# A change to a kernel

A Trainium2 kernel in raw Bass. Each change is traced through the code before it is run; then its result is given, and at the end why.

## The inputs

From the reference program:

~~~python
D_MODEL = 1024
BATCH = 1
SEQ = 1024
DEPTH = 2
DEC_BATCH = 8
DEC_SEQ = 1
PAST_LEN = 4096
PAGE_SIZE = 128
HEAD_DIM = 64
A_WIDTH = D_MODEL // 2
CONV_W = 3
B_HEADS = (D_MODEL // 2) // HEAD_DIM
B_KV_HEADS = 2
SWA_WINDOW = 128
C_WIDTH = D_MODEL // 2
POOL_WINDOWS = (2, 4, 8, 16)
POOL_GROUPS = len(POOL_WINDOWS)
POOL_GC = C_WIDTH // POOL_GROUPS
POOL_PAD = max(POOL_WINDOWS) - 1
D_HEADS = (D_MODEL // 2) // HEAD_DIM
DIL_PATTERNS = ((128, 1), (512, 4), (2048, 16))
DIL_MAX_WINDOW = max(w for w, _ in DIL_PATTERNS)
MEM_LEN = 256
CA_HEADS = 4
CA_HEAD_DIM = D_MODEL // CA_HEADS
FFN_HIDDEN = -(-8 * D_MODEL // (3 * 256)) * 256
N_EVEN = (DEPTH + 1) // 2
N_ODD = DEPTH // 2
EVEN_IN = 3 * A_WIDTH + (B_HEADS + 2 * B_KV_HEADS) * HEAD_DIM
EVEN_SPLITS = (A_WIDTH, 2 * A_WIDTH, 3 * A_WIDTH, 3 * A_WIDTH + B_HEADS * HEAD_DIM,
               3 * A_WIDTH + (B_HEADS + B_KV_HEADS) * HEAD_DIM)
EVEN_MIX = A_WIDTH + B_HEADS * HEAD_DIM
RMS_EPS = 1e-6
~~~

The reference program's inputs, by name, type and shape:

~~~text
x_prompt: float32 [1, 1024, 1024]
x_sample: float32 [8, 1, 1024]
mem_prompt: float32 [1, 256, 1024]
cache_conv: float32 [1, 8, 2, 512]
cache_swa_k: float32 [1, 8, 128, 2, 64]
cache_swa_v: float32 [1, 8, 128, 2, 64]
state_pool: float32 [1, 8, 15, 512]
cache_dil_k: float32 [1, 8, 2048, 8, 64]
cache_dil_v: float32 [1, 8, 2048, 8, 64]
cache_mem_k: float32 [2, 8, 256, 4, 256]
cache_mem_v: float32 [2, 8, 256, 4, 256]
norm_mix: float32 [2, 1024]
norm_ca: float32 [2, 1024]
norm_mem: float32 [2, 1024]
norm_ffn: float32 [2, 1024]
norm_final: float32 [1024]
w_in_even: float32 [1, 1024, 2304]
conv_w: float32 [1, 3, 512]
sinks: float32 [1, 8]
w_out_even: float32 [1, 1024, 1024]
w_in_odd: float32 [1, 1024, 2048]
pool_w: float32 [1, 4, 128, 128]
pool_scale: float32 [1, 512]
w_out_odd: float32 [1, 1024, 1024]
w_ca_q: float32 [2, 1024, 1024]
w_ca_kv: float32 [2, 1024, 2048]
w_ca_o: float32 [2, 1024, 1024]
w_ffn_in: float32 [2, 1024, 5632]
w_ffn_out: float32 [2, 2816, 1024]
~~~

## The kernel

This version passes the check below. Parts that the changes do not touch are left out, as marked.

~~~python
from contextlib import ExitStack
import numpy as np
import concourse.bass as bass
from concourse import mybir
F32 = mybir.dt.float32
F32R = mybir.dt.float32r
ALU = mybir.AluOpType
ACT = mybir.ActivationFunctionType
AX_X = mybir.AxisListType.X
P = 128
D = 1024
SEQ = 1024
# ... lines 13 to 22 left out
HEAD = 64
# ... lines 24 to 31 left out
QB = SEQ // P
# ... lines 33 to 35 left out
JOBS = {"swa": [(qb, (0, 1)) for qb in reversed(range(QB))],
        "mem": [(qb, (0,)) for qb in range(QB)]}
STRIDE = {"swa": 256, "mem": 256}
RING = {"swa": 3, "mem": 2}
BLOCK_ORDER = (0, 1, 2, 3, 4, 5, 6, 7)
CLASSES = 4
FAR = P // CLASSES
PIECES = [(qb, max(0, qb - 1), min(2, qb + 1), FAR * max(0, qb - 1)) for qb in BLOCK_ORDER]
SAMPLE_S = 5
SCORE_ORDER = list(range(SAMPLE_S)) + ["sample"] + list(range(SAMPLE_S, len(PIECES)))
HALVES = [2 if piece[3] else 1 for piece in PIECES] + [1]
P1_WIDTH = [max(P * piece[2] + piece[3] for piece in PIECES[slot::3]) for slot in range(3)]
def halves_until(k):
    return sum(HALVES[:len(PIECES) if k == "sample" else k])
def blocks_of(k, half):
    return range(-(-PIECES[k][3] // P) if half else PIECES[k][2])
def place_in_half(h, half, b):
    return 512 * half + 256 * h + P * b
def source_block(k, h, half, b):
    return P1_WIDTH[k % 3] * h + (0 if half else PIECES[k][3]) + P * b
BIAS_ORDER = SCORE_ORDER
# ... lines 57 to 128 left out
def job_events(n):
    return {e: n for e in ("scored", "peaked", "biased", "exped", "inverted", "normed", "turned", "turned_in",
                           "mixed", "mixed_out")} | {"drawn": 1, "redrawn": 1}
# ... lines 132 to 134 left out
def phases():
# ... lines 136 to 138 left out
    for l in range(2):
        out.append((f"norm_mix{l}", 1, 0, PER_NORM | ({} if l else {"mix_inverted": 3, "mix_spread": 3})))
        if l == 0:
            out.append(("kv0", 1, 2, {"v_turned": 1, "v_ready": 1}))
            out.append(("att0", PAIRS, 4, job_events(len(JOBS["swa"]) + 1)
                        | {"q_spread": 1, "sunk": len(JOBS["swa"]) + 1}))
        else:
            out.append(("pool1", 1, 4, {"delta_ready": 4, "pooled": 12, "pooled_out": 12}))
            out.append(("att1pre", 1, 1, {}))
            n = len(PIECES)
            for i in range(PAIRS):
# ... lines 150 to 156 stand in the diff
        out.append((f"norm_ca{l}", 1, 0, PER_NORM | MEM_NORM))
        out.append((f"crosspre{l}", 1, 1, {}))
        for h in range(CA_HEADS):
            out.append((f"cross{l}_{h}", 1, 6 if h < CA_HEADS - 1 else 5,
                        job_events(len(JOBS["mem"]) + 1) | {"q_spread": 1, "v_turned": 1, "v_ready": 1}))
        out.append((f"casplit{l}", 1, 0, {"hi_ready": 12, "lo_ready": 12}))
        out.append((f"caout{l}", 4, 2, {"squared": 6, "added": 6}))
        out.append((f"norm_ffn{l}", 1, 0, {"zeroed": 1, "summed": 1, "rooted": 1, "rsqrted": 3, "col_inverted": 1, "col_scaled": 1,
# ... lines 165 to 189 left out
CREDIT = {"unit_split": 2, "unit_started": 1, "freed_dve": 6, "peaked": 1, "exped": 1,
          "turned": 1, "mixed_out": 1, "added": 2}
N_UNITS = sum(turns * units for _, turns, units, _ in PHASES)
def at(event, phase, turn=0, k=0):
    base = CREDIT.get(event, 0)
    for name, turns, _, events in PHASES:
        per = events.get(event, 0)
        if name == phase:
            return turn * per + (base + k)
        base += turns * per
    raise KeyError(phase)
# ... lines 201 to 203 left out
def chunk_ready(source):
    def value(t, k):
# ... lines 206 to 210 left out
        return at("lo_ready", source, 0, pieces.index((t, k // 2)) + 1) if k % 2 == 0 else None
# ... lines 212 to 214 left out
def bank_wait(phase, turn, p):
# ... lines 216 to 218 left out
    bank = plan[p][0]
    before = [j for j in range(p - 1, -1, -1) if plan[j][0] == bank]
# ... lines 221 to 223 left out
    done = sum(w == who for _, w in plan[:j + 1])
    total = sum(w == who for _, w in plan)
# ... lines 226 to 266 left out
def key_blocks(kind, job):
    qb = JOBS[kind][job][0]
# ... lines 269 to 291 left out
def program(nc, dram):
    ctx = ExitStack()
    with ctx:
# ... lines 295 to 309 left out
        ident = place("ident", [P, P])
# ... lines 311 to 322 left out
        def over(*items, start=None):
            at_, out = start or region, []
# ... lines 325 to 353 left out
        bias1, inv1 = binv1[:, 0:4], binv1[:, 4:8]
# ... lines 355 to 417 left out
        lin3 = ctx.enter_context(nc.psum_tensor("linear", [P, 4 * 512], F32))
# ... lines 419 to 421 left out
        ps_o = lin3[:, 1536:2048]
# ... lines 423 to 437 left out
        sem = {n: ctx.enter_context(nc.semaphore(n)) for n in names}
# ... lines 439 to 496 left out
        def _(pool):
# ... lines 498 to 503 left out
            def high(out, src):
                pool.tensor_scalar(out, src, 1.0, 0.0, ALU.mult, ALU.add).then_inc(sem["hi_split"], 1)
# ... lines 506 to 594 left out
        def _(pe):
# ... lines 596 to 622 left out
            def begin(phase, t, chunks, hi, lo, slot, u=0):
# ... lines 624 to 626 left out
                if chunks[0] == 0:
# ... lines 628 to 630 left out
                    else:
                        pe.wait_ge(sem["peaked"], at("peaked", f"att1_{PAIRS - 1}", 0, len(PIECES) + 1))
# ... lines 633 to 658 left out
            def turn_values(phase, turn, k, v, n, new):
# ... lines 660 to 663 left out
                pe.transpose(ps_o[0:BATCH_S, 0:P], v[:, SEQ:TOK], ident[:]).then_inc(sem["v_turned"], 1)
            def attention_step(phase, turn, kind, q, k, vnat, vnew, qd, p, pt, ps, ks, vs, drawn, emptied, part=0, slots=None, turn_v=None):
# ... lines 666 to 668 left out
                def step(what, job):
                    s, t = jobs_before + order_s(kind, job), jobs_before + order_t(job, n)
                    if what == "S":
# ... lines 672 to 697 left out
                        else:
                            kb, nb = key_blocks(kind, job)
                            qb, heads = JOBS[kind][job]
# ... lines 701 to 709 left out
                    elif what == "T":
# ... lines 711 to 727 left out
                        mm.then_inc(sem["turned"], 1)
                    elif what == "R":
                        pe.wait_ge(sem["drawn"], at("drawn", phase, turn, part + 1))
# ... lines 731 to 734 left out
                    else:
                        if kind == "mem" and job == 0:
                            pe.wait_ge(sem["v_ready"], at("v_ready", phase, turn, part + 1))
                        pe.wait_ge(sem["turned_in"], at("turned_in", phase, turn, t + 1))
                        if job == n - 1:
                            pe.wait_ge(sem["drawn"], at("drawn", phase, turn, part + 1))
# ... lines 741 to 764 left out
                        else:
                            kb, nb = key_blocks(kind, job)
# ... lines 767 to 772 left out
                        mm.then_inc(sem["mixed"], 1)
# ... lines 774 to 807 left out
            def cross(l):
# ... lines 809 to 814 left out
                pe.matmul(ps_o[:, 0:MEM], ones[:], mem_sum[:], start=True, stop=True).then_inc(sem["mem_summed"], 1)
# ... lines 816 to 881 left out
            def ffn(l):
                def first_pair(ph, source):
                    norm = f"norm_ffn{l}"
                    def bank_free(b, t):
# ... lines 886 to 892 left out
                        elif b in (3, 6, 5):
                            pe.wait_ge(sem["freed_dve"], done + 2 * FIRST_READS.index({3: 1, 6: 0, 5: 3}[b]) + t + 1)
                    for b, part in FIRST_STEPS:
                        name = PRODUCTS[b]
                        if part == 0:
                            pe.wait_ge(sem["block_split"], at("block_split", ph, 0, FIRST_ORDER.index(b) + 1))
                        for t in range(2):
                            if part == 0:
                                bank_free(b, t)
                            for kp in (2 * part, 2 * part + 1):
                                if t == 0:
                                    pe.wait_ge(sem["combo_lo"], at("combo_lo", norm, 0, LO_ORDER.index((kp, name)) + 1))
# ... lines 905 to 924 left out
                def spread_roots(tiles):
                    pe.wait_ge(sem["freed_dve"], at("freed_dve", f"ffnpre{l}", 0, 2 * FIRST_READS.index(4) + 2))
# ... lines 927 to 959 left out
                def down_pair(g, u):
                    ph, y = f"ffndown{l}", y_split[g % 2]
                    for b, name in enumerate(PRODUCTS):
                        pe.wait_ge(sem["block_split"], at("block_split", ph, g, 7 * u + b + 1))
                        for m in range(2):
# ... lines 965 to 967 left out
                            for t in range(2):
                                tokens = slice(PART * t, PART * t + PART)
                                for kp in range(2):
                                    if u == 0 and m == 0 and t == 0:
                                        pe.wait_ge(sem["y_lo"], at("y_lo", ph, g, DOWN_SPLITS.index((name, kp)) + 1))
# ... lines 973 to 1004 left out
                def columns_of(t, squares, start=True, stop=True):
                    for j, o in enumerate(range(0, TILE, P)):
                        m = min(P, TILE - o)
                        mm = pe.matmul(final_columns[t][j][0:m, :], squares[:, o:o + m], ones[:, 0:1], start=start, stop=stop,
                                       skip_group_check=True)
# ... lines 1010 to 1059 left out
            def mix_columns(t):
# ... lines 1061 to 1066 left out
                for j, o in enumerate(range(a, b, P)):
                    m = min(P, b - o)
                    mm = pe.matmul(lin[5][0:m, 3 * j + t:3 * j + t + P], rs[:, o:o + m], ones[:], start=True, stop=True,
                                   skip_group_check=True)
# ... lines 1071 to 1153 left out
            def dilated(i):
# ... lines 1155 to 1157 left out
                def score(k):
                    pe.wait_ge(sem["peaked"], at("peaked", ph, 0, SCORE_ORDER.index(k)))
                    if k == "sample":
# ... lines 1161 to 1165 left out
                        for j, (o, w, a) in enumerate(todo):
                            mm = pe.matmul(o, w, a, start=(j < 4), stop=(j >= len(todo) - 4), skip_group_check=True)
                    else:
                        qb, kb, nb, far = PIECES[k]
                        pe.wait_ge(sem["freed_dve"], at("freed_dve", ph, 0, 3 if i == PAIRS - 1 else 4 if k == 0 else 6))
                        for of, start, end, step_ in (("far", 0, far * CLASSES, CLASSES), ("near", P * kb, P * kb + P * nb, 1)):
                            for h in range(2):
                                for r in range(CLASSES if end > start else 0):
                                    rows, first = slice(HEAD * h, HEAD * h + HEAD), start + (r if of == "far" else 0)
                                    to = 512 * h + (0 if of == "far" else far)
                                    mm = pe.matmul(ps_s[FAR * r:FAR * r + FAR, to:to + (end - start) // step_],
                                                   q1_of[i][rows, P * qb + r:P * qb + P:CLASSES], keys1[i][rows, first:end:step_],
                                                   start=True, stop=True, skip_group_check=True)
                    mm.then_inc(sem["scored"], 1)
                def turn(k):
                    pe.wait_ge(sem["exped"], at("exped", ph, 0, SCORE_ORDER.index(k) + 1))
                    done = halves_until(k)
                    if k == 0 and i < PAIRS - 1:
                        pe.wait_ge(sem["v_ready"], at("v_ready", ph, 0, 1))
                    if k == 0 and i == PAIRS - 1:
                        pe.wait_ge(sem["mixed_out"], at("mixed_out", ph))
                    if k == "sample":
                        pe.wait_ge(sem["normed"], at("normed", ph, 0, 1))
                        pe.wait_ge(sem["turned_in"], at("turned_in", ph, 0, done))
# ... lines 1190 to 1195 stand in the diff
                        for h in range(2):
                            for b in blocks_of(k, half):
# ... lines 1198 to 1208 stand in the diff
                        todo = [(to(b), pt1[:, row(m, b):row(m, b) + 32], vs[:, b, m, :]) for m in range(3) for b in range(BATCH_S)]
                        todo += [(to(b), pt1[0:BATCH_S, row(3, b):row(3, b) + 32], vnew1[:, :]) for b in range(BATCH_S)]
                        for j, (o, w, a) in enumerate(todo):
                            mm = pe.matmul(o, w, a, start=(j < 4), stop=(j >= len(todo) - 4), skip_group_check=True)
                        mm.then_inc(sem["mixed"], 1)
                        return
# ... lines 1215 to 1242 stand in the diff
                        score(k)
                    elif what == "T":
                        turn(k)
                    elif what == "V":
                        mix(k)
                    else:
                        pe.wait_ge(sem["drawn"], at("drawn", ph, 0, 1))
                        for b in range(2):
                            mm = pe.transpose(ps_t[:, P * b:P * b + P], drawn1[:, P * b:P * b + P], ident[:])
# ... lines 1252 to 1254 left out
            for i in range(PAIRS):
# ... lines 1256 to 1288 left out
                else:
                    pe.wait_ge(sem["turned_in"], at("turned_in", ph, 0, HALVES[0]))
# ... lines 1291 to 1310 left out
        def _(act):
            def past_waits():
                act.sem_inc(gate_sem["act"], 1)
            def copy(out, in_, **kw):
                return act.activation(out, in_, ACT.Copy, **kw)
# ... lines 1316 to 1323 left out
            def follow(source, turn, k, n, a, b, sq=None, banks=sq_banks):
# ... lines 1325 to 1332 left out
                if hi is not None:
                    copy(flat(hi[:, n, a:b]), flat(xs), scale=gain).then_inc(sem["hi_ready"], 1)
# ... lines 1335 to 1338 left out
            def high_piece(mix, hi, t, q):
                c, (a, b) = slice(2 * q, 2 * q + 2), TILES[t]
                copy(hi[:, c, a:b], mix[:, c, a:b]).then_inc(sem["hi_ready"], 1)
# ... lines 1342 to 1349 left out
            def values_in(vnat, vnew, phase, turn, k):
                act.wait_ge(sem["v_turned"], at("v_turned", phase, turn, k + 1))
                copy(vnat[:, :, :], ps_t[:, 0:1024].rearrange("p (b d) -> p b d", b=QB))
                copy(vnew[:, :], ps_o[0:BATCH_S, 0:P]).then_inc(sem["v_ready"], 1)
            def attention(phase, turn, kind, mix, chunk, p, pt, ps, drawn, part=0, values=None, store=None, ahead={}, redrawn=True):
                n = len(JOBS[kind])
                before = part * (n + 1)
                scale = 1.0 / 16.0 if kind == "mem" else 1.0 / 8.0
                nkb = {"swa": 1, "mem": 2}[kind]
                wide = 512 if kind == "mem" else 256
                for g, group in enumerate(groups(kind, emptying=True)):
                    if store and g == len(JOBS[kind]):
                        store()
                    for what, job in group:
# ... lines 1364 to 1369 left out
                        if what == "S":
                            act.wait_ge(sem["biased"], at("biased", phase, turn, s + 1))
                            if kind == "mem" and job != "sample" and job >= 2:
                                act.wait_ge(sem["turned"], at("turned", phase, turn, before + job - 1))
                            heads = (0,) if job == "sample" else JOBS[kind][job][1]
                            m = P
                            for u, h in enumerate(heads):
# ... lines 1377 to 1379 left out
                                else:
                                    at_ = STRIDE[kind] * u
# ... lines 1382 to 1393 left out
                        elif what == "T":
                            act.wait_ge(sem["turned"], at("turned", phase, turn, t + 1))
# ... lines 1396 to 1401 left out
                            mm.then_inc(sem["turned_in"], 1)
# ... lines 1403 to 1416 left out
                        elif job == "sample":
                            act.wait_ge(sem["mixed"], at("mixed", phase, turn, t + 1))
                            past_waits()
                            copy(drawn[:, 0:wide], ps_o[:, 0:wide]).then_inc(sem["drawn"], 1)
                        else:
                            act.wait_ge(sem["mixed"], at("mixed", phase, turn, t + 1))
# ... lines 1423 to 1426 left out
                            else:
                                qb, heads = JOBS[kind][job]
# ... lines 1429 to 1432 left out
            def cross(l):
# ... lines 1434 to 1441 left out
                for h in range(CA_HEADS):
# ... lines 1443 to 1449 left out
                    def values_turned():
# ... lines 1451 to 1454 left out
                        copy(vnatc[:, :, :], ps_t[:, 512:1024].rearrange("p (m d) -> p m d", m=2)).then_inc(sem["v_ready"], 1)
# ... lines 1456 to 1471 left out
                def high(kp, *names):
                    for name in names:
                        copy(combination("hi", kp, name), combination("val", kp, name)).then_inc(sem["combo_hi"], 1)
# ... lines 1475 to 1513 left out
                copy(combination("hi", 3, "T1"), hid_val[:, 1, 0:HALF]).then_inc(sem["combo_hi"], 1)
# ... lines 1515 to 1530 left out
            def first_roots(l, ahead):
# ... lines 1532 to 1534 left out
                for t, (a, b) in enumerate(TILES):
                    act.wait_ge(sem["spread_out"], at("spread_out", ph, 0, t + 1))
                    copy(rs[:, a:b], ffn_spread_banks[t][:, 0:TILE]).then_inc(sem["rsqrted"], 1)
            a11, a12, a21, a22 = (w_raw[:, s, 512 * k:512 * k + 512] for s in range(2) for k in range(2))
            block_of = (a11, w_sum[:, 1, :], a12, a21, w_sum[:, 0, :], a22, w_sum[:, 1, :])
            def first_copy(l):
                ph = f"ffnpre{l}"
                for t in range(2):
# ... lines 1543 to 1545 left out
                    copy(gate[:, 1, PART * t:PART * t + PART], lin[FIRST_BANKS[0][t]][:, 0:PART]).then_inc(sem["freed_dve"], 1)
            def first_cast(l, b):
# ... lines 1548 to 1555 left out
                copy(w_hi[:, place_ // 2, 512 * (place_ % 2):512 * (place_ % 2) + 512], block_of[b]).then_inc(sem["hi_cast"], 1)
            def ffn(l):
# ... lines 1558 to 1571 left out
                def hid_high(n):
                    c, half = quarters[n]
                    copy(hid_hi[:, c, half], hid_last[:, c, half]).then_inc(sem["hid_hi"], 1)
# ... lines 1575 to 1581 left out
                def high(g, k):
# ... lines 1583 to 1586 left out
                    copy(y_split[g % 2][:, kp, 0, n, :], y_val[g % 2][:, kp, 1, n, :]).then_inc(sem["y_hi"], 1)
# ... lines 1588 to 1624 left out
                def cast(b, ph, i, m, raw, later=0):
# ... lines 1626 to 1634 left out
                    copy(w_hi[:, b % 4 // 2, 512 * (b % 2):512 * (b % 2) + 512], block).then_inc(sem["hi_cast"], 1)
# ... lines 1636 to 1715 left out
                def gain_of(n):
                    last = slice(*TILES[2])
                    copy(answer[:, n, last], x[:, n, last], scale=gains[:, GAINS.index("final"), n:n + 1]).then_inc(sem["last_gained"], 1)
# ... lines 1719 to 1752 left out
            def high_parts(t):
                a, b = TILES[t]
                for n in range(CH):
# ... lines 1756 to 1759 left out
                    copy(h_hi[:, n, a:b], x[:, n, a:b], scale=gains[:, GAINS.index("mix0"), n:n + 1]).then_inc(sem["hi_ready"], 1)
# ... lines 1761 to 1772 left out
            def mix_rows(t):
                act.wait_ge(sem["mix_spread"], at("mix_spread", "norm_mix0", 0, t + 1))
                copy(rs[:, slice(*TILES[t])], lin[(4, 5, 4)[t]][:, 0:TILE]).then_inc(sem["rsqrted"], 1)
            high_parts(0)
            act.dma_start(x[:, :, TILE * 2:TOK], dram["x"][:, :, TILE * 2:TOK]).then_inc(loads["x2"], 16)
            act.dma_start(ident[:], dram["ident"]).then_inc(loads["consts"], 16)
# ... lines 1779 to 1815 left out
            def out_and_memory(l, mix):
# ... lines 1817 to 1824 left out
                g = GAINS.index(f"mem{l}")
# ... lines 1826 to 1828 left out
                for i in range(4):
                    follow_turn(f"out{l}", i)
                    if i < 2:
# ... lines 1832 to 1835 left out
                        for c in range(4 * i, 4 * i + 4):
                            mm = copy(mem_hi[:, c, :], mem_raw[:, c, :], scale=gains[:, g, c:c + 1])
# ... lines 1838 to 1841 left out
                act.activation(mem_rs[:], ps_o[:, 0:MEM], ACT.Sqrt, bias=eps[:, 0:1], scale=1.0 / D).then_inc(sem["mem_rooted"], 1)
# ... lines 1843 to 1849 left out
            def pool_out(g):
                for t, (a, b) in enumerate(TILES):
                    act.wait_ge(sem["pooled"], at("pooled", "pool1", 0, 3 * g + t + 1))
                    copy(mix1[:, g, a:b], sum_banks[t][:, 0:TILE], scale=pool_gain[:, g:g + 1]
# ... lines 1854 to 1863 left out
            def dilated(i):
                ph = f"att1_{i}"
                def exponential(k):
                    act.wait_ge(sem["biased"], at("biased", ph, 0, BIAS_ORDER.index(k) + 1))
                    if k == "sample":
                        act.activation(ps1[:, :], ps1[:, :], ACT.Exp, scale=1.0 / 8.0, bias=bias[:, 0:1], accum_out=den[:, 0:1]
                                       ).then_inc(sem["exped"], 1)
                        load_slot(i, "dil_v", "v_slot")
                        return
                    _, _, nb, far = PIECES[k]
                    if k >= 2:
                        act.wait_ge(sem["inverted"], at("inverted", ph, 0, BIAS_ORDER.index(k - 2) + 1))
                    for h in range(2):
                        piece = p1[k % 3][:, P1_WIDTH[k % 3] * h:P1_WIDTH[k % 3] * h + far + P * nb]
                        c, d = 2 * (k % 2) + h, 4 * (k % 2) + h
# ... lines 1879 to 1891 stand in the diff
                        act.wait_ge(sem["tile_done"], at("tile_done", ph, 0, 6))
                        high_piece(mix1, h_hi, *SOONER[n])
                    if what == "S":
                        if SCORE_ORDER.index(k):
                            exponential(SCORE_ORDER[SCORE_ORDER.index(k) - 1])
                        if k == (4 if i == PAIRS - 1 else 1):
                            act.wait_ge(values_out, 16 * i + 16)
                            if i:
                                act.wait_ge(sem["mixed"], at("mixed", ph))
                            act.dma_start(vfar1[:, :, :], v_scratch.rearrange("(s j r) d -> j s (r d)", s=2, r=CLASSES)
                                          ).then_inc(loads["vfar"], 16)
                        if k == 5 and i < PAIRS - 1:
                            act.wait_ge(sem["freed_dve"], at("freed_dve", ph, 0, 9))
                            act.dma_start(dram["dil_k_out" if i + 1 == PAIRS - 1 else "dil_v_out"][i + 1], v1[:, :]).then_inc(stored["v"], 16)
                    elif what == "T":
                        done = halves_until(k)
                        if k == "sample":
                            act.wait_ge(sem["mixed"], at("mixed", ph, 0, done))
# ... lines 1910 to 1915 stand in the diff
                            act.wait_ge(sem["mixed"], at("mixed", ph, 0, done + half - 1 if k and HALVES[k - 1] > 1 else done))
                            c = slice(512 * half, 512 * half + 512)
                            out, in_ = (t[:, c].rearrange("p (u n) -> p u n", u=2) for t in (pt1, ps_t))
                            w, rest = P * len(blocks_of(k, half)), PIECES[k][3] % P if half else 0
                            full = w - P if rest else w
                            if full:
                                mm = copy(out[:, :, 0:full], in_[:, :, 0:full])
                            if rest:
                                mm = copy(out[:, :, full:w], in_[:, :, full:w], scale=rows1[:, rest // FAR - 1:rest // FAR])
# ... lines 1925 to 1931 stand in the diff
                        if i < PAIRS - 1:
                            load_slot(i + 1, "dil_k", "k_slot")
                    elif what == "R":
                        act.wait_ge(sem["redrawn"], at("redrawn", ph, 0, 1))
                        for h in range(2):
                            r = HEAD * h
                            mm = copy(mix1[r:r + HEAD, 4 + i, SEQ:TOK].rearrange("p (c n) -> p c n", c=2),
                                      ps_t[r:r + HEAD, h:h + 272].rearrange("p (c n) -> p c n", c=2)[:, :, 0:136:34])
                        mm.then_inc(sem["mixed_out"], 1)
# ... lines 1941 to 1946 left out
            for i in range(PAIRS):
# ... lines 1948 to 1954 left out
                values_in(vnat1, vnew1, ph, 0, 0)
                act.wait_ge(sem["v_ready"], at("v_ready", ph, 0, 1))
                act.wait_ge(loads["vfar"], 16 * i)
                act.dma_start(v_scratch.rearrange("(b p) d -> p b d", b=QB), vnat1[:, :, :]).then_inc(values_out, 16)
# ... lines 1959 to 1972 left out
            out_and_memory(1, mix1)
# ... lines 1974 to 1980 left out
        def _(dve):
# ... lines 1982 to 1996 left out
            def low_part(source, turn, k, n, a, b):
# ... lines 1998 to 2000 left out
                dve.scalar_tensor_tensor(flat(lo[:, n, a:b]), flat(x[:, n, a:b]), gains[:, g, n],
                                         flat(hi[:, n, a:b]).bitcast(F32), ALU.mult, ALU.subtract).then_inc(sem["lo_ready"], 1)
# ... lines 2003 to 2016 left out
            def empty(phase, turn, p, out, factor, w=TILE):
                dve.wait_ge(sem["tile_done"], at("tile_done", phase, turn, p + 1))
                dve.tensor_tensor(out, lin[tile_plan(phase)[p][0]][:, 0:w], factor, ALU.mult).then_inc(sem["freed_dve"], 1)
# ... lines 2020 to 2034 left out
            def attention_ops(phase, turn, kind, p, ps, mask, smask, part=0):
                n = len(JOBS[kind])
                before = part * (n + 1)
                scale = 1.0 / 16.0 if kind == "mem" else 1.0 / 8.0
# ... lines 2039 to 2044 left out
                def bias_of(job):
# ... lines 2046 to 2052 left out
                    else:
                        dve.wait_ge(sem["turned"], at("turned", phase, turn, before + (0 if job == "sample" else max(0, job - RING[kind] + 1))))
# ... lines 2055 to 2068 left out
                    dve.tensor_scalar(bias[0:m, c], peak[0:m, c], -scale, None, ALU.mult).then_inc(sem["biased"], 1)
                def normalise(job):
# ... lines 2071 to 2080 left out
                    dve.reciprocal(inv[0:m, c], total[0:m, c]).then_inc(sem["inverted"], 1)
                    dve.wait_ge(sem["inverted"], at("inverted", phase, turn, s + 1))
# ... lines 2083 to 2100 left out
            def spread(q, qd, ph, turn, part, at_freed):
# ... lines 2102 to 2105 left out
                dve.tensor_copy(cols[HEAD:P, 1:2 * P:34], q[HEAD:P, SEQ:TOK]).then_inc(sem["q_spread"], 1)
# ... lines 2107 to 2154 left out
            def combine(l):
# ... lines 2156 to 2161 left out
                def value(kp, name, of, out=None):
                    c, half = 2 * kp + int(of[1]) - 1, slice(HALF * (int(of[2]) - 1), HALF * int(of[2]))
                    count[0] += 1
                    dve.scalar_tensor_tensor(combination("val", kp, name) if out is None else out, x[:, c, half], gains[:, g, c:c + 1], rs_ca[:, half],
                                             ALU.mult, ALU.mult).then_inc(sem["t_made"], 1)
# ... lines 2167 to 2192 left out
                def weight_low(b):
                    place_ = FIRST_SLOT[b]
                    out, hi = (w[:, place_ // 2, 512 * (place_ % 2):512 * (place_ % 2) + 512] for w in (w_lo, w_hi))
                    dve.wait_ge(sem["hi_cast"], at("hi_cast", pre, 0, FIRST_CASTS.index(b) + 1))
# ... lines 2197 to 2321 left out
                def scaled(n, roots_, product):
                    c, half = FIRST_QUARTERS[n]
                    dve.wait_ge(sem["rsqrted"], at("rsqrted", ph, 0, roots_))
                    dve.wait_ge(sem["freed_dve"], at("freed_dve", f"ffnpre{l}", 0, 2 * FIRST_READS.index(product) + 2))
                    dve.tensor_tensor(gate[:, c, half], gate[:, c, half], rs[:, half], ALU.mult).then_inc(sem["gate_ready"], 1)
# ... lines 2327 to 2366 left out
            def gate_read(ph, i, p, b):
                read_pair(ph, i, p, b, (gate[:, 1, FIRST], gate[:, 0, SECOND], gate[:, 1, SECOND]), rs[:, FIRST], gate[:, 0, FIRST])
                if b >= 4:
                    c, half = QUARTERS[b - 3]
                    dve.wait_ge(sem["freed_dve"], at("freed_dve", ph, i, p + 2 * b + 2))
                    dve.tensor_tensor(gate[:, c, half], gate[:, c, half], rs[:, half], ALU.mult).then_inc(sem["gate_ready"], 1)
            def first_read(l, b):
# ... lines 2374 to 2377 left out
                for t in range(2):
                    tokens = slice(PART * t, PART * t + PART)
                    bank = lin[FIRST_BANKS[b][t]][:, 0:PART]
                    def read_before(product):
                        dve.wait_ge(sem["freed_dve"], at("freed_dve", ph, 0, 2 * FIRST_READS.index(product) + t + 1))
                    dve.wait_ge(sem["tile_done"], at("tile_done", ph, 0, 2 * FIRST_ORDER.index(b) + t + 1))
# ... lines 2384 to 2395 left out
            def up_read(ph, i, b, stores):
# ... lines 2397 to 2402 left out
                if b >= 4:
                    c, half = QUARTERS[b - 3]
                    dve.wait_ge(sem["freed_dve"], at("freed_dve", ph, i, 2 * b + 2))
                    dve.tensor_tensor(hid_out[:, c, half], hid_val[:, c, half], gate[:, c, half], ALU.mult).then_inc(sem["hid_done"], 1)
            def join(name, one, two, op):
                dve.tensor_tensor(hid_joined[:, T_SLOT[name], :], one, two, op).then_inc(sem["joined"], 1)
            def regate(ph, i, n, order=QUARTERS):
                c, half = order[n]
                dve.wait_ge(sem["gated"], at("gated", ph, i, n + 1))
                dve.tensor_tensor(gate[:, c, half], gate[:, c, half], rs[:, half], ALU.mult).then_inc(sem["regated"], 1)
# ... lines 2413 to 2417 left out
            def ffn(l):
                b11, b12, b21, b22 = (hid_out[:, c, half] for c in range(2) for half in (FIRST, SECOND))
                made = lambda name: hid_joined[:, T_SLOT[name], :]
                def late_regate(ph, i, b):
                    c, half = QUARTERS[b + 2]
                    dve.wait_ge(sem["gated"], at("gated", ph, i))
                    dve.tensor_tensor(gate[:, c, half], gate[:, c, half], rs[:, half], ALU.mult).then_inc(sem["regated"], 1)
# ... lines 2425 to 2601 left out
            def first_turn(i):
# ... lines 2603 to 2606 left out
                dve.tensor_scalar(sink8[:], cur[:, 19:22], 8.0, None, ALU.mult).then_inc(dve_step, 1)
# ... lines 2608 to 2615 left out
                for position in range(2 * FILL_TILES + 1):
# ... lines 2617 to 2619 left out
                    if position == 14:
# ... lines 2621 to 2623 left out
                        dve.tensor_tensor(conv_t[:, :], conv_t[:, :], rs[:, :], ALU.mult).then_inc(dve_step, 1)
# ... lines 2625 to 2642 left out
                    if position == 12:
                        dve.wait_ge(sem["freed_dve"], at("freed_dve", "att0", i, 9))
                        dve.tensor_scalar(conv_t[:, 0:SEQ], conv_u[:, 0:SEQ], cur[:, 0:1], None, ALU.mult)
                        dve.tensor_scalar(conv_t[:, SEQ:TOK], past(0), cur[:, 0:1], None, ALU.mult).then_inc(dve_step, 1)
# ... lines 2647 to 2696 left out
            for g, w in enumerate(POOL_WINDOWS):
# ... lines 2698 to 2720 left out
                dve.scalar_tensor_tensor(d[:, 16:SEQ], win[:, 16:SEQ], 1.0 / w, u[:, 16:SEQ], ALU.mult, ALU.subtract)
                chained(dve.tensor_tensor(head, win[:, 0:16], pool_rcp[:, g, :], ALU.mult))
# ... lines 2723 to 2725 left out
                dve.scalar_tensor_tensor(d[:, SEQ:TOK], pool_s[:, 1, :], 1.0 / w, u[:, SEQ:TOK], ALU.mult, ALU.subtract
# ... lines 2727 to 2735 left out
            def dilated(i):
                ph = f"att1_{i}"
                def peaks(k):
                    n = SCORE_ORDER.index(k)
                    dve.wait_ge(sem["scored"], at("scored", ph, 0, n + 1))
                    past_waits()
                    if k == "sample":
# ... lines 2743 to 2745 left out
                        dve.tensor_scalar(bias[:, 0:1], peak[:, 0:1], -1.0 / 8.0, None, ALU.mult).then_inc(sem["biased"], 1)
                        return
                    _, _, nb, far = PIECES[k]
                    w = far + P * nb
                    dve.wait_ge(sem["turned"], at("turned", ph, 0, halves_until(max(0, k - 2))))
                    c = 4 * (k % 2)
                    for h in range(2):
                        at_ = P1_WIDTH[k % 3] * h
                        op = dve.tensor_tensor_reduce(p1[k % 3][:, at_:at_ + w], ps_s[:, 512 * h:512 * h + w], mask1[:, 448 - w:448],
                                                      1.0, NEG, ALU.add, ALU.max, peak1[:, c + h:c + h + 1])
                    op.then_inc(sem["peaked"], 1)
                    if k >= 2:
                        dve.wait_ge(sem["exped"], at("exped", ph, 0, SCORE_ORDER.index(k - 2) + 1))
                    dve.wait_ge(sem["peaked"], at("peaked", ph, 0, n + 1))
                    dve.tensor_scalar(bias1[:, 2 * (k % 2):2 * (k % 2) + 2], peak1[:, c:c + 2], -1.0 / 8.0, None, ALU.mult
                                      ).then_inc(sem["biased"], 1)
                def invert(k):
                    dve.wait_ge(sem["exped"], at("exped", ph, 0, SCORE_ORDER.index(k) + 1))
                    n = BIAS_ORDER.index(k)
                    if k == "sample":
                        dve.reciprocal(inv[:, 0:1], den[:, 0:1]).then_inc(sem["inverted"], 1)
                        dve.wait_ge(sem["inverted"], at("inverted", ph, 0, n + 1))
                        dve.tensor_scalar(sel["dil"][:], token_mask[:], ps1[:, 384:385], inv[:, 0:1], ALU.mult, ALU.mult)
                        dve.tensor_scalar(ps1[:, 0:384], ps1[:, 0:384], inv[:, 0:1], None, ALU.mult).then_inc(sem["normed"], 1)
# ... lines 2770 to 2783 stand in the diff
                        for n in LAST_SPLITS.get(k, ()) if i == PAIRS - 1 else ():
                            past_waits()
                            split("split1", mix1, h_hi, h_lo, SOONER[n:n + 1], n)
# ... lines 2787 to 2793 stand in the diff
            last = None
            for i in range(PAIRS):
                ph = f"att1_{i}"
                step = dilated(i)
                def woven(table, position, do):
                    for what, k in table.get(position, ()) if do else ():
                        do(what, k)
                woven(DIL_DRAIN, 0, last)
# ... lines 2802 to 2807 left out
                spread(q1_of[i], qd1, ph, 0, 0, at("freed_dve", ph, 0, 3))
# ... lines 2809 to 2837 left out
            out_and_memory(1, mix1)
# ... lines 2839 to 2844 left out
def unit_list(i):
# ... lines 2846 to 2853 left out
    pair_cols = [np.r_[HEAD * c:HEAD * c + HEAD, HEAD * (4 + c):HEAD * (4 + c) + HEAD] for c in range(PAIRS)]
# ... lines 2855 to 2894 left out
def masks():
# ... lines 2896 to 2907 left out
    far = CLASSES * ((QB - 1) * FAR + query[:, None] // CLASSES - np.arange((QB - 2) * FAR)[None, :])
    both = dilated(np.concatenate([far, near], axis=1)).astype(np.float32)
# ... lines 2910 to 2979 left out
~~~

## The check

Each version is built for the chip and then run in the instruction-level simulator with its race detector on. The run must end, and the outputs must be finite and agree with the reference within bounds. A version can fail by a data race, a semaphore race, a deadlock, NaN or inf, wrong values, a read of memory that it has not written, or a refusal by the build. The simulator fills memory that was never written with NaN and refuses most reads of bytes that still belong to an earlier tile.

## Change 1, to the kernel above

~~~diff
--- before.py
+++ after.py
@@ -150,7 +150,7 @@
                 out.append((f"att1_{i}", 1, 3 if i < PAIRS - 1 else 2,
                             {"q_spread": 1, "v_turned": 1, "v_ready": 1, "scored": n + 1, "peaked": n + 1,
                              "biased": len(BIAS_ORDER), "exped": n + 1, "inverted": QB + 1, "normed": 1,
-                             "turned": sum(HALVES), "turned_in": sum(HALVES), "mixed": sum(HALVES), "spread": QB, "fanned": QB, "laid": QB, "scaled": QB, "drawn": 1,
+                             "turned": sum(HALVES), "turned_in": sum(HALVES), "mixed": sum(HALVES), "weighed": QB, "righted": QB, "placed": QB, "drawn": 1,
                              "redrawn": 1, "mixed_out": 1}))
         out.append((f"split{l}", 1, 0, {"hi_ready": 12, "lo_ready": 12}))
         out.append((f"out{l}", 4, 2, tiles(6)))
@@ -1190,6 +1190,7 @@
                         for b in range(3):
                             pe.transpose(ps_t[:, P * b:P * b + P], ps1[:, P * b:P * b + P], ident[:])
                         pe.transpose(ps_t[0:BATCH_S, 384:512], sel["dil"][:], ident[:]).then_inc(sem["turned"], 1)
+                        right(QB - 1)
                         return
                     for half in range(HALVES[k]):
                         pe.wait_ge(sem["turned_in"], at("turned_in", ph, 0, done + half - 1 if k and HALVES[k - 1] > 1 else done))
@@ -1198,11 +1199,18 @@
                                 to, at_ = place_in_half(h, half, b), source_block(k, h, half, b)
                                 mm = pe.transpose(ps_t[:, to:to + P], p1[k % 3][:, at_:at_ + P], ident[:])
                         mm.then_inc(sem["turned"], 1)
+                    if k:
+                        right(k - 1)
+                def right(k):
+                    pe.wait_ge(sem["weighed"], at("weighed", ph, 0, k + 1))
+                    pe.wait_ge(sem["placed"], at("placed", ph, 0, k))
+                    c = P * (k % 2)
+                    pe.transpose(ps_o[:, P:2 * P], drawn1[:, c:c + P], ident[:]).then_inc(sem["righted"], 1)
                 def mix(k):
                     done = halves_until(k)
                     if k == "sample":
                         pe.wait_ge(sem["turned_in"], at("turned_in", ph, 0, done + 1))
-                        pe.wait_ge(sem["scaled"], at("scaled", ph, 0, QB))
+                        pe.wait_ge(sem["placed"], at("placed", ph, 0, QB))
                         pe.wait_ge(loads["v_slot"], 16 * (5 + i))
                         row = lambda m, b: P * m + 32 * (b % 4)
                         to = lambda b: ps_o[32 * (b % 4):32 * (b % 4) + 32, P * (b // 4):P * (b // 4) + P]
@@ -1215,28 +1223,27 @@
                     qb, kb, nb, far = PIECES[k]
                     if k == 0 and i == PAIRS - 1:
                         pe.wait_ge(sem["v_ready"], at("v_ready", ph, 0, 1))
-                    pe.wait_ge(sem["scaled"], at("scaled", ph, 0, k))
+                    pe.wait_ge(sem["placed"], at("placed", ph, 0, k))
                     pe.wait_ge(sem["turned_in"], at("turned_in", ph, 0, done + 1))
                     for m in blocks_of(k, 0):
                         for h in range(2):
-                            r, at_ = HEAD * h, place_in_half(h, 0, m)
-                            mm = pe.matmul(ps_o[r:r + HEAD, 0:P], vnat1[:, kb + m, r:r + HEAD], pt1[:, at_:at_ + P],
-                                           start=(m == 0), stop=(m == nb - 1 and not far), skip_group_check=True)
+                            for c in range(CLASSES):
+                                at_ = place_in_half(h, 0, m) + FAR * c
+                                mm = pe.matmul(ps_o[FAR * c:FAR * c + FAR, HEAD * h:HEAD * h + HEAD], pt1[:, at_:at_ + FAR],
+                                               vnat1[:, kb + m, HEAD * h:HEAD * h + HEAD], start=(m == 0 and h == 0),
+                                               stop=(m == nb - 1 and not far), skip_group_check=True)
                     mm.then_inc(sem["mixed"], 1)
                     if far:
                         pe.wait_ge(loads["vfar"], 16 * i + 16)
                         pe.wait_ge(sem["turned_in"], at("turned_in", ph, 0, done + 2))
                         for b in blocks_of(k, 1):
-                            for c in range(CLASSES):
-                                for h in range(2):
-                                    r, at_ = HEAD * h, place_in_half(h, 1, b) + FAR * c
-                                    mm = pe.matmul(ps_o[r:r + HEAD, FAR * c:FAR * c + FAR], vfar1[:, b, P * c + r:P * c + r + HEAD],
-                                                   pt1[:, at_:at_ + FAR], start=False, stop=(b == blocks_of(k, 1)[-1]),
-                                                   skip_group_check=True)
+                            for h in range(2):
+                                for c in range(CLASSES):
+                                    at_, from_ = place_in_half(h, 1, b) + FAR * c, P * c + HEAD * h
+                                    mm = pe.matmul(ps_o[FAR * c:FAR * c + FAR, HEAD * h:HEAD * h + HEAD], pt1[:, at_:at_ + FAR],
+                                                   vfar1[:, b, from_:from_ + HEAD], start=False,
+                                                   stop=(b == blocks_of(k, 1)[-1]), skip_group_check=True)
                         mm.then_inc(sem["mixed"], 1)
-                    pe.wait_ge(sem["fanned"], at("fanned", ph, 0, k + 1))
-                    c = P * (k % 2)
-                    pe.transpose(ps_o[:, P:2 * P], drawn1[:, c:c + P], ident[:]).then_inc(sem["spread"], 1)
                 def step(what, k):
                     past_waits()
                     if what == "S":
@@ -1879,13 +1886,11 @@
                         mm = act.activation(piece, piece, ACT.Exp, scale=1.0 / 8.0, bias=bias1[:, c:c + 1],
                                             accum_out=den1[:, d:d + 1])
                     mm.then_inc(sem["exped"], 1)
-                def fan(k):
-                    act.wait_ge(sem["inverted"], at("inverted", ph, 0, BIAS_ORDER.index(k) + 1))
-                    if k >= 2:
-                        act.wait_ge(sem["spread"], at("spread", ph, 0, k - 1))
-                    c = 2 * (k % 2)
-                    copy(drawn1[:, P * (k % 2):P * (k % 2) + P].rearrange("p (h n) -> p h n", h=2),
-                         inv1[:, c:c + 2].rearrange("p (h n) -> p h n", n=1).to_broadcast([P, 2, HEAD])).then_inc(sem["fanned"], 1)
+                def lay(k):
+                    act.wait_ge(sem["righted"], at("righted", ph, 0, k + 1))
+                    qb = PIECES[k][0]
+                    copy(mix1[:, 4 + i, P * qb:P * qb + P].rearrange("p (a r) -> p r a", r=CLASSES),
+                         ps_o[:, P:2 * P].rearrange("p (r a) -> p r a", r=CLASSES)).then_inc(sem["placed"], 1)
                 def step(what, k):
                     past_waits()
                     for n in LAST_SPLITS.get(k, ()) if i == PAIRS - 1 and what == "S" else ():
@@ -1910,6 +1915,7 @@
                             act.wait_ge(sem["turned"], at("turned", ph, 0, done + 1))
                             copy(pt1[:, 0:384], ps_t[:, 0:384])
                             copy(pt1[0:BATCH_S, 384:512], ps_t[0:BATCH_S, 384:512]).then_inc(sem["turned_in"], 1)
+                            lay(QB - 1)
                             return
                         for half in range(HALVES[k]):
                             act.wait_ge(sem["turned"], at("turned", ph, 0, done + half + 1))
@@ -1925,7 +1931,8 @@
                             mm.then_inc(sem["turned_in"], 1)
                         if k == 6:
                             exponential(SCORE_ORDER[-1])
-                        fan(k)
+                        if k:
+                            lay(k - 1)
                     elif what == "V" and k == "sample":
                         act.wait_ge(sem["mixed"], at("mixed", ph, 0, sum(HALVES)))
                         copy(drawn1[:, 0:256], ps_o[:, 0:256]).then_inc(sem["drawn"], 1)
@@ -2770,14 +2777,16 @@
                         return
                     c = 4 * (k % 2)
                     dve.reciprocal(inv1[:, 2 * (k % 2):2 * (k % 2) + 2], den1[:, c:c + 2]).then_inc(sem["inverted"], 1)
-                def scale(k):
-                    qb = PIECES[k][0]
-                    dve.wait_ge(sem["spread"], at("spread", ph, 0, k + 1))
-                    out = mix1[:, 4 + i, P * qb:P * qb + P].rearrange("p (a r) -> p r a", r=CLASSES)
-                    by_class = lambda ap: ap.rearrange("p (r a) -> p r a", r=CLASSES)
-                    dve.tensor_copy(out, by_class(ps_o[:, P:2 * P])).then_inc(sem["laid"], 1)
-                    dve.wait_ge(sem["laid"], at("laid", ph, 0, k + 1))
-                    dve.tensor_tensor(out, by_class(ps_o[:, 0:P]), out, ALU.mult).then_inc(sem["scaled"], 1)
+                def weigh(k):
+                    dve.wait_ge(sem["mixed"], at("mixed", ph, 0, halves_until(k) + HALVES[k]))
+                    if k >= 2:
+                        dve.wait_ge(sem["righted"], at("righted", ph, 0, k - 1))
+                    by_head = lambda ap: ap.rearrange("p (h n) -> p h n", h=2)
+                    c = 2 * (k % 2)
+                    dve.wait_ge(sem["inverted"], at("inverted", ph, 0, BIAS_ORDER.index(k) + 1))
+                    dve.tensor_tensor(by_head(drawn1[:, P * (k % 2):P * (k % 2) + P]), by_head(ps_o[:, 0:P]),
+                                      inv1[:, c:c + 2].rearrange("p (h n) -> p h n", n=1).to_broadcast([P, 2, HEAD]), ALU.mult
+                                      ).then_inc(sem["weighed"], 1)
                 def step(what, k):
                     if what == "S":
                         peaks(k)
@@ -2787,7 +2796,7 @@
                     elif what == "T" and k != "sample":
                         invert(k)
                     elif what == "V" and k != "sample":
-                        scale(k)
+                        weigh(k)
                     if (what, k) == ("S", 6):
                         invert("sample")
                 return step
~~~

### Trace

1. Hunks in order.
- Events of `att1_i`: `spread`, `fanned`, `laid`, `scaled` become `weighed`, `righted`, `placed`, QB = 8 each.
- PE `turn("sample")`: adds `right(7)`.
- PE `turn(k)`: adds `right(k - 1)`; new `right` transposes `drawn1[:, c:c + P]` into `ps_o[:, P:2 * P]`.
- PE `mix("sample")`: waits on `placed` 8.
- PE `mix(k)`: waits on `placed` k; `pt1` becomes stationary, outputs `ps_o[32c:32c+32, 64h:64h+64]`, `start=(m == 0 and h == 0)`; the trailing transpose goes.
- ACT: `fan` becomes `lay` (reads `ps_o[:, P:2 * P]`, writes `mix1`), called as `lay(7)` and `lay(k - 1)`.
- DVE: `scale` becomes `weigh` (reads `ps_o[:, 0:P]` and `inv1`, writes `drawn1`).

2. Counts. `right` and `lay` run for 0..6 from T(1)..T(7) and for 7 from T("sample"): 8 each. `weigh` runs for k = 0..7: 8. HALVES is [1,1,2,2,2,2,2,2,1], sum 15. `weigh(0)` waits for `mixed` base+1, `weigh(2)` for 2+2 = 4, `weigh(7)` for 12+2 = 14, each the last increment of `mix(k)`. The list `names` is left out; whether it follows the renamed events cannot be read.

3. Accumulation. `ps_o = lin3[:, 1536:2048]` is 512 fp32 columns, one bank. For m = 0, h = 0, each c starts quadrant c and clears the bits of that bank × quadrant. The Trainium skill, "PSUM — Partial Sum Buffer", gives as one idiom that works for two groups open at once in a bank × quadrant: only the first matmul there starts, and the later group, on disjoint columns, finds clear bits and overwrites. `right(k - 1)` precedes `mix(k)`'s starts, so no open group is disturbed, and `lay(k - 1)` has read its data by the wait on `placed` k.

4. Layout and operands. Stationary `pt1[:, at_:at_ + 32]` is 128 keys × 32 queries of class c, moving `vnat1[:, kb + m, 64h:64h+64]` is 128 keys × 64; output starts at partition 0, 32, 64 or 96, all SBUF inputs at partition 0. Rows of `ps_o` are queries in (r, a) order, as in `score`, so `inv1[:, c + h]` scales per partition correctly. The transpose gives (h, d) × (r, a), and `lay` places element (r, a) at token 4a + r. `weigh` has one PSUM tensor input. Values agree with the old form.

5. The bank of `ps_o` within a phase. `mix(k)` → `mixed` → `weigh(k)` → `weighed` → `right(k)` → `righted` → `lay(k)` → `placed` → `mix(k + 1)`. For k = 3: `weigh(3)` at `mixed` 6, `right(3)` at `weighed` 4, `lay(3)` at `righted` 4, `mix(4)` at `placed` 4. `mix("sample")` waits for `placed` 8, then ACT copies `ps_o[:, 0:256]` after `mixed` 15. Every access to the bank lies on one chain. At the phase start `mix(0)` follows the `v_ready` wait, which covers the copy of `ps_o[0:BATCH_S, 0:P]`.

6. `drawn1`. `weigh(2)` overwrites half 0 after `righted` 1, which is `right(0)`'s read; `weigh(7)` waits for `righted` 6, `right(5)`. The sample copy to `drawn1[:, 0:256]` follows `lay(7)`, which waited for `righted` 8. Does `weigh(0)` of phase i+1 overwrite what step R of phase i reads on PE? `weigh(0)` waits for a `mixed` increment from PE, issued after R if R sits earlier in the drain table; that table is left out. Matmuls complete in program order by the PSUM page, which would close it.

7. Can the new chain lock? ACT's copies in T(k) wait for `mixed` up to `done`, so V(k-1) precedes them, and PE `mix(k)` needs `turned_in` done+1: PE order is V(k-1), T(k), V(k). `right(k - 1)` blocks PE until DVE reaches `weigh(k - 1)`. DVE steps ahead of it include `invert` up to k-1 and `peaks` of scores issued on PE before that V step, whose waits (`turned` up to piece k'-3, `exped` k'-2) precede the block. ACT `lay(k - 1)` stands after the increment of `turned_in`, and PE `right(k - 1)` needs nothing later from ACT. `exponential(7)` at T(6) precedes `lay(5)` and needs `biased` of `peaks(7)`; S(7) on DVE ahead of T(6) supplies it. T("sample") must follow V(7): the old ACT wait `mixed` 14 in T("sample") and the PE need of `turned_in` 15 in `mix("sample")` agree with that. No cycle shows in the printed lines.

8. `inv1` reuse. `weigh(k)` reads columns 2(k%2):+2, `invert(k + 2)` overwrites them on the same engine with only `dve.wait_ge(sem["exped"], ...)`. Is the read finished? The old reader `fan(k)` stood on ACT. Now the route is `weighed` k+1 → `right(k)` in T(k+1) → `lay(k)` on ACT in T(k+1). `exped` of k+2 comes from `exponential(k + 2)`, issued at the score step after S(k+2). It covers `weigh(k)` only if that step comes after T(k+1) on ACT. For k = 5, `exponential(7)` at T(6) stands before `lay(5)`, so `invert(7)` has no wait that covers `weigh(5)`. Both are on DVE, whose queue the PSUM page calls strict FIFO, with the read issued first; `peaks` likewise waits on `turned`. The read after write is closed by the explicit `inverted` wait in `weigh`.

9. `mix1` readers: the writer of `mix1[:, 4 + i, block]` moves from DVE `scale` to ACT `lay`. In the last pair, ACT `high_piece(mix1, h_hi, *SOONER[n])` reads `mix1` at S steps named by `LAST_SPLITS`, after `act.wait_ge(sem["tile_done"], at("tile_done", ph, 0, 6))` only, and DVE `split` reads it too. Was `scaled` part of their order? No printed ACT line waited on `scaled`, so in the passing code these early pieces are covered by other waits, which points to chunks written before this pair's; `SOONER` is left out. For earlier pairs, `placed` 8 reaches PE `mix("sample")`, then `mixed` 15, `drawn`, `redrawn` and `mixed_out`, just as `scaled` 8 did. PE events later than `mix("sample")` therefore still cover all eight blocks. `tile_done` of the phase comes from PE after woven drain steps, whose position is unchanged.

10. Overwrite side of `mix1`. `lay(0)` first writes chunk 4+i after `righted` 1, downstream of `mixed` base+1. The old write came after `spread` 1, at the end of `mix(0)`. The new write is later on the same chain, so earlier users of those bytes stay covered. In T("sample") `lay(7)` and the R copy write disjoint columns, 896:1024 against SEQ:TOK.

11. Removed waits. `fan`'s wait on `inverted` leaves ACT; `exponential(k + 2)` keeps its own `inverted` wait for `den1`. PE's wait on `fanned` at the end of `mix(k)` carried `inverted` k; `right(k)` now carries it through `weighed`.

12. Weighing. Accumulation flags, layout, counts and the bank chain hold on the printed lines. The riskiest new access is `lay` reading the bank that `mix(k + 1)` restarts, closed by `pe.wait_ge(sem["placed"], at("placed", ph, 0, k))`. The residual risks, in order: the same-engine overwrite of `inv1` by `invert(7)` after `weigh(5)`, which rests on queue order alone; a cycle in the unprinted step tables; the semaphore names. None is certain, and the forecast is a pass.

Verdict before the run: it passes the check (chance of passing: 62 in 100).

### Result

The version passed the check. It also gave the right result on a Trainium2 chip.

## Why change 1 passed

A near version failed with a data race:

~~~text
PsumBankConflict: PSUM bank conflict (core 0): PE WRITE(linear) and the earlier Activation READ(linear) both use PSUM bank 3, partitions 0-31, and nothing orders them: the earlier instruction is Activation instruction #1061 and engine PE is only synchronized with Activation instructions through #1060.
Prior Instruction I-19056 : ACT Activation wait:S[righted]>=1 out=[dt.float32@mix1_92_set+4128:[[8256, 128], [1, 4], [4, 32]]] in=[dt.float32@linear_set+1664:[[2048, 128], [1, 128]], 0, 1, 0] func=ActivationFunctionType.Copy  update:S[placed]++1
[cut]
~~~

From that version to this one:

~~~diff
--- before.py
+++ after.py
@@ -1224,5 +1224,5 @@
                     if k == 0 and i == PAIRS - 1:
                         pe.wait_ge(sem["v_ready"], at("v_ready", ph, 0, 1))
-                    pe.wait_ge(sem["weighed"], at("weighed", ph, 0, k))
+                    pe.wait_ge(sem["placed"], at("placed", ph, 0, k))
                     pe.wait_ge(sem["turned_in"], at("turned_in", ph, 0, done + 1))
                     for m in blocks_of(k, 0):
~~~

The exposed place is the bank of `ps_o`. `lin3[:, 1536:2048]` is bank 3 of `linear`, and the change puts four users in it: `mix` writes columns 0:128, `weigh` reads them, `right` writes 128:256, `lay` reads those.

The Trainium skill, "PSUM — Partial Sum Buffer", gives the rule: two engines must not use one bank × quadrant together, even on disjoint columns; on trn2 that ends in status 1004, and colliding reads can return wrong data.

The line that holds it is `pe.wait_ge(sem["placed"], at("placed", ph, 0, k))` in `mix(k)`. It completes the chain `mixed`, `weighed`, `righted`, `placed`.

The near version waited on `weighed` k there. That guards the bytes `mix(k)` overwrites, and `right(k - 1)` had already waited for it, so it added no order. For k = 1, which has one half, `turned_in` done+1 is incremented by the copy just before `lay(0)`, which fits the message: PE synchronized through #1060, the reader being #1061. I-19056 is `lay(0)`: it waits for `righted` 1, reads `linear_set+1664` = 1536 + 128, and increments `placed`. The PE instruction is cut from the message; it is likely the first matmul of `mix(1)`, c = 0, partitions 0-31, columns 0:64. A chip run of the near version: not run.

The trace in hindsight. The forecast was right. Step 5 decided it by laying every access to the bank on one chain, and step 12 named the `placed` wait that the near version lacked.

Step 8 errs in saying that no wait covers `weigh(5)` before `invert(7)`, and step 12 in resting that overwrite on queue order alone. The counts hold: HALVES sums to 15; `weigh` waits at 1, 4, 6, 14.

Steps 2 (`names`), 6 (drain table), 7 (step order) and 9 (`SOONER`, a guess at chunks written before) rested on left-out lines; the pass settles the names and shows no cycle. Step 5's phase-start claim is printed only for `v_ready`. The `inv1` doubt of step 8, `invert(7)` after `weigh(5)`, is closed by printed waits if DVE takes its steps in the order of step 7 (the step table is left out): `weigh(6)` stands before `invert(7)` and waits for `mixed` 12 from `mix(6)`, which waited for `placed` 6 from `lay(5)`, behind `right(5)` and `weighed` 6. The detector raised nothing and the chip result was right.

To carry over. When a change puts a second result in spare columns of a PSUM bank, make the next TensorE write wait on the semaphore of the bank's last reader, not only on the reader of the columns it overwrites; a wait on an earlier instruction of that engine does not cover it.
